# A change to a kernel

A Trainium2 kernel in raw Bass. Each change is traced through the code before it is run; then its result is given, and at the end why.

## The inputs

From the reference program:

~~~python
D_MODEL = 2048
BATCH = 1
SEQ = 256
DEPTH = 2
DEC_BATCH = 8
DEC_SEQ = 8
PAST_LEN = 2048
PAGE_SIZE = 128
M_HEADS = 8
M_DQK = D_MODEL // (2 * M_HEADS)
M_DV = D_MODEL // M_HEADS
M_CHUNK = 64
GATE_CAP = 15.0
H_DK = 128
H_HEADS = D_MODEL // H_DK
H_DV = D_MODEL // H_HEADS
H_FDIM = H_HEADS * H_DK
H_CHUNK = 32
FF_DIM = -(-8 * D_MODEL // (3 * 256)) * 256
N_MLSTM = (DEPTH + 1) // 2
N_HGRN = DEPTH // 2
M_IN = 2 * M_HEADS * M_DQK + 2 * M_HEADS * M_DV + 2 * M_HEADS
H_IN = 2 * H_FDIM + 2 * H_HEADS * H_DV
EPS = 1e-6
kernel_name = 'hybrid_mlstm_hgrn2_step'
_drawn_inputs = setup_inputs
def setup_inputs(seed: int = 0) -> dict:
    key = jax.random.key(seed)
    ks = jax.random.split(key, 24)
    nrm = jax.random.normal
    f32 = jnp.float32
    return {
        'x_prompt': nrm(ks[0], (BATCH, SEQ, D_MODEL), f32),
        'x_sample': nrm(ks[1], (DEC_BATCH, DEC_SEQ, D_MODEL), f32),
        'state_mlstm_C': 0.5 * nrm(ks[2], (N_MLSTM, DEC_BATCH, M_HEADS, M_DQK, M_DV), f32),
        'state_mlstm_n': jnp.abs(nrm(ks[3], (N_MLSTM, DEC_BATCH, M_HEADS, M_DQK), f32)),
        'state_mlstm_m': nrm(ks[4], (N_MLSTM, DEC_BATCH, M_HEADS), f32),
        'state_hgrn_S': 0.5 * nrm(ks[5], (N_HGRN, DEC_BATCH, H_HEADS, H_DK, H_DV), f32),
        'norm_mix_g': 1.0 + 0.02 * nrm(ks[6], (DEPTH, D_MODEL), f32),
        'norm_ffn_g': 1.0 + 0.02 * nrm(ks[7], (DEPTH, D_MODEL), f32),
        'norm_final_g': 1.0 + 0.02 * nrm(ks[8], (D_MODEL,), f32),
        'mlstm_w_in': nrm(ks[9], (N_MLSTM, D_MODEL, M_IN), f32) * D_MODEL ** -0.5,
        'mlstm_b_gates': jnp.concatenate([0.1 * nrm(ks[10], (N_MLSTM, M_HEADS), f32),
                                          3.0 + 3.0 * jax.random.uniform(ks[11], (N_MLSTM, M_HEADS), f32)], axis=-1),
        'mlstm_head_norm_g': 1.0 + 0.02 * nrm(ks[12], (N_MLSTM, M_HEADS * M_DV), f32),
        'mlstm_w_out': nrm(ks[13], (N_MLSTM, M_HEADS * M_DV, D_MODEL), f32) * (M_HEADS * M_DV) ** -0.5,
        'hgrn_w_in': nrm(ks[14], (N_HGRN, D_MODEL, H_IN), f32) * D_MODEL ** -0.5,
        'hgrn_lower_bounds': 0.1 * nrm(ks[15], (DEPTH, H_FDIM), f32),
        'hgrn_g_norm_g': 1.0 + 0.02 * nrm(ks[16], (N_HGRN, H_HEADS * H_DV), f32),
        'hgrn_w_out': nrm(ks[17], (N_HGRN, H_HEADS * H_DV, D_MODEL), f32) * (H_HEADS * H_DV) ** -0.5,
        'ffn_w_up': nrm(ks[18], (DEPTH, D_MODEL, 2 * FF_DIM), f32) * D_MODEL ** -0.5,
        'ffn_w_down': nrm(ks[19], (DEPTH, FF_DIM, D_MODEL), f32) * FF_DIM ** -0.5,
    }
def setup_inputs(seed=0):
    import zlib
    import numpy as np
    out = dict(_drawn_inputs(seed))
    spreads = {}
    factors = {'norm_final_g': 8.181,
     'mlstm_head_norm_g': 3.888,
     'hgrn_g_norm_g': 21.439,
     'norm_ffn_g': 2.93}
    for name, (base, spread) in spreads.items():
        noise = np.random.default_rng([zlib.crc32(name.encode()), seed]).standard_normal(out[name].shape)
        drawn = base * np.exp(spread * noise) if base else spread * noise
        out[name] = __import__('jax').numpy.asarray(drawn.astype(out[name].dtype))
    for name, factor in factors.items():
        out[name] = (out[name] * factor).astype(out[name].dtype)
    return out
~~~

## The kernel

This version passes the check below. Parts that the changes do not touch are left out, as marked.

~~~python
from contextlib import ExitStack
import concourse.bass as bass
from concourse import mybir
P = 128
D = 2048
KT = D // P
TP = 256
NB, TB = 8, 8
TS = NB * TB
T = TP + TS
ROW_GROUPS = 4
TW = T + TS
MH, MDV = 8, 256
# ... lines 14 to 21 left out
FAR = 1e30
# ... lines 23 to 28 left out
class Phase:
    def __init__(self, name, base, iters, per, k, ring, raw_before, weights, rows, columns, banks=2):
        self.name, self.base, self.iters, self.per, self.k = name, base, iters, per, k
        self.ring, self.raw_before, self.weights, self.rows, self.columns = ring, raw_before, weights, rows, columns
# ... lines 33 to 45 left out
class FirstTiles(Phase):
    ORDER = (0, 1, 2, 3, 4, 5, (0, 1), (2, 3), 6, 7)
    def __init__(self, name, base, raw_before, weights):
        super().__init__(name, base, 1, len(self.ORDER), KT, 3, raw_before, weights, weights.rearrange("(k p) m -> p k m", p=P), None)
    def small(self, s):
        return isinstance(self.ORDER[s], tuple)
# ... lines 52 to 63 left out
def plan(w_m_in, w_m_out, w_h_in, w_h_out, w_up, w_down):
    phases, raw = [], [0, 0, 0, 0]
    def add(name, iters, per, k, weights, row0, columns, ring=4, banks=2):
        rows = weights.rearrange("(k p) m -> p k m", p=P)[:, row0:row0 + k, :]
        base = phases[-1].end if phases else 0
        phases.append(Phase(name, base, iters, per, k, ring, list(raw), weights, rows, columns, banks))
        for slot in range(ring):
            raw[slot] += iters * per // ring
    def project(name, weights):
        base = phases[-1].end
        phases.append(FirstTiles(name + "_first", base, list(raw), weights))
        for s in range(phases[-1].per):
            raw[phases[-1].slot(s)] += 1
        add(name, 2, 4, KT, weights, 0, [((8 + s) * P, 4 * P) for s in range(4)])
        phases[-1].first_tile = 8
    def ffn(layer):
        for g, (first, n) in enumerate(GROUPS):
# ... lines 81 to 83 left out
    q, k, v, o = 0, MH * P, 2 * MH * P, 2 * MH * P + MH * MDV
    add("m_in", MH, 6, KT, w_m_in, 0,
        [(k, P), (v, MDV), (v + P, MDV), (q, P), (o, MDV), (o + P, MDV)], ring=3)
# ... lines 87 to 92 left out
def need(engine, semaphore, value):
    if not isinstance(value, int) or value > 0:
        engine.wait_ge(semaphore, value)
def trunk(nc, x_prompt, x_sample, C_in, n_in, m_in, S_in, norm_mix_g, norm_ffn_g, norm_final_g,
# ... lines 97 to 102 left out
    with ExitStack() as ctx:
        ctx.enter_context(nc.allow_non_contiguous_dma(reason="64 stabilisers and 16 biases, one word each"))
        def sb(name, shape, dt=F32):
            return ctx.enter_context(nc.sbuf_tensor(name, shape, dt))
        def sem(name):
            return ctx.enter_context(nc.semaphore(name))
# ... lines 109 to 112 left out
        g_lo = sb("g_lo", [P, KT, T], F32R)
# ... lines 114 to 117 left out
        ones = sb("ones", [P, P])
        tree_mask = sb("tree_mask", [P, len(LEVELS), 3 * 32], I8)
        own_group = sb("own_group", [P, ROW_GROUPS, 32], I8)
        seq_mask = sb("seq_mask", [P, NB])
        half_mask = sb("half_mask", [P, 2])
# ... lines 123 to 129 left out
        eps_col = sb("eps_col", [P, 1])
        n_cols = sb("n_cols", [P, NB, MH])
        n_new = sb("n_new", [P, (NB + 1) * MH])
        gate_cols = sb("gate_cols", [P, 3, 3, MH])
        spread = sb("spread", [P, NB + TS])
        gate_bias = sb("gate_bias", [40, 2])
        m0 = sb("m0", [MH, NB])
# ... lines 137 to 142 stand in the diff
                self.at = at
            def __call__(self, *shape, parts=P):
                n = 1
                for d in shape:
                    n *= d
                assert self.at + n <= ARENA, (self.at, n)
                v = arena[0:parts, self.at:self.at + n]
                self.at += n
# ... lines 151 to 153 left out
        def group(g):
            return slice(32 * g, 32 * g + 32)
# ... lines 156 to 161 left out
        def packed(v):
            return v.rearrange("p (g w) -> p g w", g=4)
# ... lines 164 to 168 left out
        NROWS = T + NB + TS + TW
        R_DECAY, R_INTER, R_EM = T, T + NB, T + NB + TS
        top = Carve(ARENA - (TP + P + TS))
        penal = top(TP + P + TS)
        n_stage = penal[0:(NB + 1) * MH, 0:P]
        rows_main = g_hi[:, KT - 2:, :].rearrange("p a t -> p (a t)")[:, 0:R_EM]
        head_rows = g_lo[:, KT - 2, 0:P]
        carve = Carve()
        x_tok = carve(3, D)
        vec_rows = carve(P, parts=7 * KT)
        bound_rows = carve(P, parts=2 * KT)
        n_rows = carve(P, parts=TS)
# ... lines 181 to 185 left out
        sq_diag = square.rearrange("p a t -> p (a t)")[:, 0:TP + TS]
        tree = carve(len(LEVELS), P)
        row_pick, wg = carve(40), carve(KT, 2 * MH)
        assert carve.at <= ARENA - (TP + P + TS)
        gate_parts = sumsq
        carve = Carve()
        carve.at = 2 * TW + 2 * TW + 2 * T
        z_gate, t_gate, row_b = carve(T), carve(T), carve(T)
        row_a, row_w = carve(TW), carve(TW)
        sum_restart, max_restart = carve(T), carve(T)
        rows8 = carve(NROWS, parts=MH)
        carve = Carve()
# ... lines 198 to 206 stand in the diff
        n_kept, n_head = carve(NB), carve(NB)
# ... lines 208 to 214 stand in the diff
        q_far = carve(SEG)
        at_q1 = carve.at - SEG - T + P
        q_across = arena[:, at_q1:at_q1 + 2 * (T - P)].rearrange("p (a s) -> p a s", a=2)[:, :, 0:SEG]
        hk, k0, hi_T = (carve(TW) for _ in range(3))
        k_exp = h_logf
        at_pairs = carve.at
        pairs = [carve(level_width(l)) for l in LEVELS]
# ... lines 222 to 228 left out
        S = carve(NB, P)
# ... lines 230 to 235 left out
        assert after_levels.at <= at_pairs + sum(level_width(l) for l in LEVELS)
        carve = Carve()
        fa, f_sig, f_full = carve(2, T), carve(2, T), carve(2, T)
        fu = carve(T)
        carve = Carve()
        y_tok = carve(3, D)
        y_T = carve(2, T)
        y_end = carve.at
        assert y_end <= ARENA - (TP + P + TS)
        bank = [ctx.enter_context(nc.psum_tensor(f"bank{i}", [P, 512], F32)) for i in range(8)]
        MX = bank[2:8]
# ... lines 247 to 251 left out
        squares_out = [v[:, 7:14, :].rearrange("p a t -> p (a t)")[:, half * D // 2:(half + 1) * D // 2]
                       for v in (g_hi, g_lo) for half in range(2)]
# ... lines 254 to 256 left out
        NEW_C, NEW_S = (0, 2, 3, 5), (0, 1, 2, 3)
        raw_landed = [sem(f"raw_landed{i}") for i in range(4)]
        passed = sem("passed")
        hi_done, lo_done = sem("hi_done"), sem("lo_done")
        gemm_done, evac_done = sem("gemm_done"), sem("evac_done")
        X_PARTS = ((0, 2), (2, 6), (6, 11), (11, KT))
        x_landed = [sem(f"x_landed{i}") for i in range(len(X_PARTS))]
        mix_landed, gains_landed, vectors_landed, wg_landed = (sem(n + "_landed") for n in ("mix", "gains", "vectors", "wg"))
        ones_ready, consts_ready, masks_ready = sem("ones_ready"), sem("consts_ready"), sem("masks_ready")
        x_turned, cols_turned, cols_kept = sem("x_turned"), sem("cols_turned"), sem("cols_kept")
        zeros_ready, wg_ready = sem("zeros_ready"), sem("wg_ready")
        x_kept_dve, x_kept_act = sem("x_kept_dve"), sem("x_kept_act")
        lb_diff, lb_exp = sem("lb_diff"), sem("lb_exp")
        gate_parts_done, gate_parts_kept, gates_done = sem("gate_parts_done"), sem("gate_parts_kept"), sem("gates_done")
        rows_hi, rows_ready = sem("rows_hi"), sem("rows_ready")
        gates_scaled, gates_capped, gates_summed, gates_exp = sem("gates_scaled"), sem("gates_capped"), sem("gates_summed"), sem("gates_exp")
        sq_cols_ready, sq_diag_ready = sem("sq_cols_ready"), sem("sq_diag_ready")
        rows_turned, rows_kept, m_stored = sem("rows_turned"), sem("rows_kept"), sem("m_stored")
        x_done, x_hi_done, x_sq_done, x_lo_done = sem("x_done"), sem("x_hi_done"), sem("x_sq_done"), sem("x_lo_done")
        sumsq_ready, sum_done, rstd_ready = sem("sumsq_ready"), sem("sum_done"), sem("rstd_ready")
        m_row, m_turned, m_kept, m_expo, m_weights = sem("m_row"), sem("m_turned"), sem("m_kept"), sem("m_expo"), sem("m_weights")
        m_den, m_ratio, m_oturned = sem("m_den"), sem("m_ratio"), sem("m_oturned")
# ... lines 279 to 285 stand in the diff
        g_gsig, g_scaled = sem("g_gsig"), sem("g_scaled")
        g_fsig, g_f, g_logf = sem("g_fsig"), sem("g_f"), sem("g_logf")
        g_sums, g_exps = sem("g_sums"), sem("g_exps")
        g_diff, g_pairexp = [sem(f"g_diff{i}") for i in range(3)], [sem(f"g_pairexp{i}") for i in range(3)]
        g_pair, g_keys, g_turned, g_levels = sem("g_pair"), sem("g_keys"), sem("g_turned"), sem("g_levels")
        g_ikept, g_kkept, g_ihalf, g_o, g_rstd, g_oturned = (sem("g_" + n) for n in ("ikept", "kkept", "ihalf", "o", "rstd", "oturned"))
        g_Sp = sem("g_Sp")
        g_S, g_full, g_hi_done, g_gated = sem("g_S"), sem("g_full"), sem("g_hi_done"), sem("g_gated")
        S_landed, S_stored = sem("S_landed"), sem("S_stored")
        f_a, f_sig_done, f_hidden = sem("f_a"), sem("f_sig_done"), sem("f_hidden")
        y_gained, y_turned, y_kept = sem("y_gained"), sem("y_turned"), sem("y_kept")
        y_scaled_dve, y_scaled_act, y_stored = sem("y_scaled_dve"), sem("y_scaled_act"), sem("y_stored")
# ... lines 298 to 304 left out
        def load_tile(sp, ph, it, s):
            n = ph.base + it * ph.per + s
            base, step = ph.columns[s]
            column = base + it * step if isinstance(it, int) else sp.snap(base + it * step)
            freed = n - 3 + 1
            need(sp, lo_done, 2 * freed if isinstance(it, int) else sp.snap(2 * freed))
            if not isinstance(it, int):
# ... lines 312 to 314 left out
        def half_of(ph, s, half):
            return slice(half * ph.blocks(s) * P // 2, (half + 1) * ph.blocks(s) * P // 2)
# ... lines 317 to 327 left out
        def split_low(dve, ph, it, s, parts=(0, 1)):
            n = ph.base + it * ph.per + s
            for half in parts:
                part = half_of(ph, s, half)
                dve.wait_ge(hi_done, 2 * n + half + 1)
                dve.tensor_tensor(split_into(w_lo, h_lo, ph, s)[:, part], raw[:, ph.slot(s), part],
                                  split_into(w_hi, h_hi, ph, s)[:, part].bitcast(F32), ALU.subtract).then_inc(lo_done, 1)
# ... lines 335 to 345 left out
        def small_tile(pe, ph, s, outs):
            pe.wait_ge(lo_done, 2 * (ph.base + s + 1))
            for t, out in enumerate(outs):
                for i in range(2):
                    c = slice((2 * i + t) * P, (2 * i + t + 1) * P)
# ... lines 351 to 353 left out
                    pe.matmul(out, tile_hi, g_lo[:, k, :], start=False, stop=False)
# ... lines 355 to 373 left out
        def x_tile_dve(dve, r, j, parity, first):
            if NORM_GAIN[r] is not None:
                dve.wait_ge(x_hi_done, r * KT + j + 1)
                dve.scalar_tensor_tensor(h_lo[:, bass.ds(j, 1), :], x[:, bass.ds(j, 1), :],
                                         gains[:, bass.ds(NORM_GAIN[r] + j, 1)],
                                         h_hi[:, bass.ds(j, 1), :].bitcast(F32),
                                         ALU.mult, ALU.subtract).then_inc(x_lo_done, 1)
# ... lines 381 to 391 left out
        def norm_pe(pe, r):
            pe.wait_ge(sumsq_ready, (r + 1) * KT)
            pe.matmul(MX[5][:, 0:T], ones[:, :], sumsq, start=True, stop=True).then_inc(sum_done, 1)
# ... lines 395 to 442 left out
        def _(pool):
# ... lines 444 to 447 left out
            pool.affine_select(out=ident[:, :], in_=ones[:, :], pattern=[[-1, P]], compare_op=ALU.is_equal,
                               fill=0.0, base=0, channel_multiplier=1).then_inc(ones_ready, 1)
# ... lines 450 to 462 left out
            pool.affine_select(out=penal[:, 0:TP], in_=penal[:, 0:TP], pattern=[[1, TP]], compare_op=ALU.is_ge,
                               fill=FAR, base=0, channel_multiplier=-1)
# ... lines 465 to 467 left out
            pool.affine_select(out=tail, in_=tail, pattern=[[TB, NB], [1, TB]], compare_op=ALU.is_ge,
                               fill=FAR, base=0, channel_multiplier=-1)
            pool.affine_select(out=seq_mask[:, :], in_=seq_mask[:, :], pattern=[[-TB, NB]], compare_op=ALU.is_ge,
                               fill=0.0, base=0, channel_multiplier=1)
            starts = [[-80, 2], [-32, 2], [-TB, 2]]
            pool.affine_select(out=quarters, in_=quarters, pattern=starts, compare_op=ALU.is_ge,
                               fill=0.0, base=0, channel_multiplier=1)
            pool.drain()
            pool.affine_select(out=quarters, in_=quarters, pattern=[[-step, n] for step, n in starts], compare_op=ALU.is_ge,
                               fill=0.0, base=TB - 1, channel_multiplier=-1)
            pool.affine_select(out=seq_mask[:, :], in_=seq_mask[:, :], pattern=[[TB, NB]], compare_op=ALU.is_ge,
                               fill=0.0, base=TB - 1, channel_multiplier=-1)
            pool.affine_select(out=tail, in_=tail, pattern=[[-TB, NB], [0, TB]], compare_op=ALU.is_ge,
                               fill=FAR, base=0, channel_multiplier=1)
# ... lines 482 to 488 left out
            levels = [(tree[:, i, :].rearrange("p (n h r) -> p n h r", h=2, r=l)[:, :, 1, :], P // (2 * l), l)
                      for i, l in enumerate(LEVELS[1:])]
# ... lines 491 to 495 left out
            for v, n, l in levels:
                pool.affine_select(out=v, in_=v, pattern=[[-2 * l, n], [0, l]], compare_op=ALU.is_ge,
                                   fill=0.0, base=0, channel_multiplier=1)
            pool.affine_select(out=diag, in_=diag, pattern=[[-1, P]], compare_op=ALU.is_equal,
                               fill=0.0, base=0, channel_multiplier=1)
            pool.affine_select(out=own_group[:, :, :], in_=own_group[:, :, :], pattern=[[-32, ROW_GROUPS], [0, 32]],
                               compare_op=ALU.is_ge, fill=0.0, base=0, channel_multiplier=1)
            pool.drain()
            for v, n, l in levels:
                pool.affine_select(out=v, in_=v, pattern=[[2 * l, n], [0, l]], compare_op=ALU.is_ge,
                                   fill=0.0, base=l - 1, channel_multiplier=-1)
            pool.affine_select(out=own_group[:, :, :], in_=own_group[:, :, :], pattern=[[32, ROW_GROUPS], [0, 32]],
                               compare_op=ALU.is_ge, fill=0.0, base=31, channel_multiplier=-1)
            pool.drain()
            for j in range(1, ROW_GROUPS):
# ... lines 511 to 516 left out
            pool.affine_select(out=sample, in_=sample, pattern=[[0, len(LEVELS)], [0, 32]], compare_op=ALU.is_ge,
                               fill=0.0, base=TS - 1, channel_multiplier=-1).then_inc(masks_ready, 1)
# ... lines 519 to 521 left out
            pool.dma_start(m_prompt[0].rearrange("a h -> h a"), row_m[0:MH, TP - 1:TP]).then_inc(m_stored, 16)
            pool.dma_start(m_out[0].rearrange("b h -> h b"), row_m[0:MH, TP + TB - 1:T:TB]).then_inc(m_stored, 16)
            pool.wait_ge(m_stored, 32)
            def store_C(h):
                pool.wait_ge(m_C1, h + 1)
                apart(pool)
                at = h
                pool.dma_start(C_dst[bass.ds(at, 1)], C).then_inc(C_stored, 16)
                pool.dma_start(C_prompt[0, 0, bass.ds(at, 1)], C_p).then_inc(C_stored, 16)
# ... lines 531 to 537 left out
            pool.dma_start(n_out[0].rearrange("b h c -> (b h) c"), n_stage[0:TS, :]).then_inc(n_stored, 16)
            pool.dma_start(n_prompt[0, 0], n_stage[TS:TS + MH, :]).then_inc(n_stored, 16)
# ... lines 540 to 542 left out
            def store_S(h):
                pool.wait_ge(g_S, h + 1)
                apart(pool)
                at = h
                pool.dma_start(S_dst[bass.ds(at, 1)], S).then_inc(S_stored, 16)
                pool.dma_start(S_prompt[0, 0, bass.ds(at, 1)], S_p).then_inc(S_stored, 16)
# ... lines 549 to 555 left out
        def _(act):
# ... lines 557 to 574 left out
            for at, out in enumerate(squares_out):
                b, half = divmod(at, 2)
                last = act.activation(out, x_tok[:, b, half * D // 2:(half + 1) * D // 2], ACT.Square,
                                      accum_out=sq_cols[:, at:at + 1])
# ... lines 579 to 581 left out
            def gate_rows():
# ... lines 583 to 590 left out
                act.activation(t_gate[32:32 + MH], t_gate[32:32 + MH], ACT.Ln, bias=ones[32:32 + MH, 0:1]).then_inc(gates_capped, 1)
# ... lines 592 to 595 left out
                act.activation(rows8[:, R_EM:R_EM + TP], row_m[0:MH, 0:TP], ACT.Exp, scale=-1.0)
                act.activation(in_quarters(rows8[:, R_EM + TP:]), packed(row_m[0:MH, TP:T]), ACT.Exp, scale=-1.0)
# ... lines 598 to 601 left out
            def m2(h):
                act.wait_ge(m_turned, h + 1)
                need(act, m_C1, h)
                act.activation(k_tok, MX[2][:, 0:3 * P].rearrange("p (a b) -> p a b", a=3), ACT.Copy)
                act.wait_ge(m_expo, h + 1)
                act.activation(spread[:, :], MX[0][:, T:T + NB + TS], ACT.Copy).then_inc(m_kept, 1)
                act.activation(att[:, 0:TP + P], att[:, 0:TP + P], ACT.Exp, scale=-1.0)
                act.activation(in_quarters(att[:, TP + P:]), in_quarters(att[:, TP + P:]), ACT.Exp, scale=-1.0).then_inc(m_weights, 1)
# ... lines 610 to 616 stand in the diff
                act.wait_ge(m_den, h + 1)
                for b in range(3):
                    last = act.activation(hs_tok[:, b, :], NUMERATORS[b][:, 0:MDV], ACT.Square, accum_out=sums[:, b:b + 1])
                last.then_inc(m_sq, 1)
                act.wait_ge(m_ratio, h + 1)
                act.activation(m_rs, sums, ACT.Ln, scale=1.0 / MDV, bias=eps_col[:, :])
                act.drain()
                act.activation(m_rs, m_rs, ACT.Exp, scale=-0.5).then_inc(m_rstd, 1)
# ... lines 625 to 647 left out
            def keep_y(j, parity):
# ... lines 649 to 651 left out
                at = j * P if isinstance(j, int) else act.snap(j * P)
                act.activation(y_tok[:, 0:2, bass.ds(at, P)], tile[:, 0:TP].rearrange("p (b c) -> p b c", b=2), ACT.Copy)
                act.activation(y_tok[0:TS, 2:3, bass.ds(at, P)],
                               tile[0:TS, TP:TP + P].rearrange("p (b c) -> p b c", b=1), ACT.Copy).then_inc(y_kept, 1)
# ... lines 656 to 673 left out
            def ffn(layer, r_in, r_out):
                pairs = 0
                for g, (first, n) in enumerate(GROUPS):
# ... lines 677 to 815 left out
        def _(dve):
# ... lines 817 to 831 left out
            for j in range(KT):
                dve.wait_ge(x_hi_done, j + 1)
                need(dve, x_kept_act, (j + 1) // 2)
                dve.scalar_tensor_tensor(h_lo[:, j, :], TURNED[j % 5][:, 0:T], gains[:, j:j + 1], h_hi[:, j, :].bitcast(F32),
                                         ALU.mult, ALU.subtract).then_inc(x_lo_done, 1)
# ... lines 837 to 848 left out
            dve.scalar_tensor_tensor(raw[0:TS, 3, :], x_tok[0:TS, 2, :], 1.0, x_tok[0:TS, 2, :], ALU.mult, ALU.mult,
                                     accum_out=sq_cols[0:TS, 4:5])
# ... lines 851 to 856 left out
            for b, n in enumerate((P, P, TS)):
# ... lines 858 to 860 left out
            def gate_rows():
# ... lines 862 to 864 left out
                for v, fill in ((sum_restart, 0.0), (max_restart, -FAR)):
                    dve.memset(v[0:MH, 0:1], fill)
                    dve.memset(v[0:MH, TP:T:TB], fill)
                dve.wait_ge(cols_turned, 2)
                dve.tensor_copy(bound_cols[:, 2:4, :], bank[3][:, 0:2 * KT].rearrange("p (l k) -> p l k", l=2))
                dve.tensor_copy(n_cols[:, :, :], bank[3][:, 2 * KT:2 * KT + TS].rearrange("p (b h) -> p b h", b=NB))
# ... lines 871 to 881 left out
                for l in range(2):
                    last = dve.tensor_tensor(bound_cols[:, l, :], bound_cols[:, 2 + l, :], bounds[:, 0, :], ALU.subtract)
# ... lines 884 to 897 left out
                dve.tensor_tensor(row_a[0:MH, 0:T], row_a[0:MH, 0:T], row_b[0:MH], ALU.subtract)
                dve.drain()
                dve.tensor_copy(row_m[0:MH], row_a[0:MH, 0:T])
                dve.tensor_copy(row_a[0:MH, T:TW], row_a[0:MH, TP:T])
                dve.drain()
                dve.tensor_scalar(row_m[0:MH, 0:1], row_a[0:MH, 0:1], 0.0, None, ALU.max)
                dve.tensor_tensor(row_m[0:MH, TP:T:TB], row_a[0:MH, TP:T:TB], m0[:, :], ALU.max)
                dve.drain()
                M = rows8[:, 0:T]
                dve.tensor_tensor_scan(M, max_restart[0:MH], row_m[0:MH], 0.0, ALU.add, ALU.max)
                dve.drain()
                M_seq = M[:, TP:T].rearrange("p (b t) -> p b t", b=NB)
                M_end = M_seq[:, :, TB - 1:TB]
                dve.tensor_tensor(row_m[0:MH], row_b[0:MH], M, ALU.add)
                dve.tensor_scalar(row_w[0:MH, 0:TP], row_a[0:MH, 0:TP], M[:, TP - 1:TP], None, ALU.subtract)
                dve.tensor_tensor(row_w[0:MH, TP:T].rearrange("p (b t) -> p b t", b=NB),
                                  row_a[0:MH, TP:T].rearrange("p (b t) -> p b t", b=NB),
                                  M_end.to_broadcast((MH, NB, TB)), ALU.subtract)
                dve.tensor_tensor(row_w[0:MH, T:TW].rearrange("p (b t) -> p b t", b=NB),
                                  row_a[0:MH, T:TW].rearrange("p (b t) -> p b t", b=NB),
                                  M_end.to_broadcast((MH, NB, TB)), ALU.subtract)
                dve.tensor_tensor(rows8[:, R_DECAY:R_INTER], m0[:, :], M[:, TP + TB - 1:T:TB], ALU.subtract)
                dve.tensor_tensor(rows8[:, R_INTER:R_EM].rearrange("p (b t) -> p b t", b=NB),
                                  m0[:, :].rearrange("p (b a) -> p b a", a=1).to_broadcast((MH, NB, TB)), M_seq,
                                  ALU.subtract).then_inc(gates_summed, 1)
            def lower_bounds():
# ... lines 924 to 933 left out
                dve.tensor_tensor(bounds[:, 0, :], bounds[:, 0, :], bound_cols[:, 2, :], ALU.subtract)
                dve.drain()
                dve.tensor_scalar(bounds[:, 1, :], bounds[:, 0, :], -1.0, 1.0, ALU.mult, ALU.add)
            def keep_gate_columns():
                dve.wait_ge(rows_turned, 1)
                turned = MX[1][:, 0:3 * 3 * MH].rearrange("p (w b h) -> p w b h", w=3, b=3)
                dve.tensor_copy(gate_cols[:, :, :, :], turned).then_inc(rows_kept, 1)
                dve.wait_ge(rows_hi, 1)
# ... lines 942 to 948 stand in the diff
            def evac_scaled(out, b, scale=None, cols=slice(0, T)):
                src = bank[b][:, cols]
                if scale is None:
                    return dve.tensor_tensor(out, src, rstd[:, cols], ALU.mult)
                return dve.scalar_tensor_tensor(out, src, scale, rstd[:, cols], ALU.mult, ALU.mult)
            def evac_twice(out, b, scale=None):
                evac_scaled(out[:, 0:T], b, scale)
                return evac_scaled(out[:, T:TW], b, scale, slice(TP, T))
# ... lines 957 to 965 left out
            def m1(h):
                need(dve, m_turned, h)
                dve.tensor_scalar(head_rows, ones[:, :], head_of_row[:, bass.ds(h, 1)], None, ALU.mult).then_inc(m_row, 1)
            def m2(h):
                dve.wait_ge(m_turned, h + 1)
                for out, src, blk in ((slice(0, TP), slice(0, TP), 0), (slice(TP, TP + P), slice(P, TP), 1)):
                    dve.scalar_tensor_tensor(att[:, out], MX[0][:, src], gate_cols[:, 0, blk, bass.ds(h, 1)],
                                             penal[:, out], ALU.subtract, ALU.max)
                dve.scalar_tensor_tensor(in_quarters(att[:, TP + P:]), packed(MX[0][:, TP:T]), gate_cols[:, 0, 2, bass.ds(h, 1)],
                                         packed(penal[:, TP + P:]), ALU.subtract, ALU.max).then_inc(m_expo, 1)
# ... lines 976 to 982 stand in the diff
                dve.tensor_copy(n_head.rearrange("p (b a) -> p b a", a=1), n_cols[:, :, bass.ds(h, 1)])
                dve.tensor_tensor(one_by_one(q_old), by_group(qT[:, TP:T]), by_group(spread[:, NB:]), ALU.mult).then_inc(m_qw, 1)
            def m5(h):
                dve.wait_ge(m_scores, h + 1)
# ... lines 987 to 996 stand in the diff
                    b = sequence(g, u)
                    last = dve.scalar_tensor_tensor(C[:, b, :], C[:, b, :], spread[:, b:b + 1],
                                                    MX[NEW_C[g]][:, u * MDV:(u + 1) * MDV], ALU.mult, ALU.add)
                return last
            def m6(h):
                dve.wait_ge(m_num, h + 1)
                for b in range(3):
                    last = dve.tensor_copy(den[:, b:b + 1], NUMERATORS[b][:, MDV:MDV + 1])
# ... lines 1005 to 1008 left out
                dve.tensor_tensor(den.rearrange("p (b a) -> p b a", a=1), den.rearrange("p (b a) -> p b a", a=1),
                                  gate_cols[:, 2, :, bass.ds(h, 1)], ALU.max)
# ... lines 1011 to 1020 left out
                for b in range(3):
                    last = dve.tensor_scalar(hs_tok[:, b, :], NUMERATORS[b][:, 0:MDV], den_inv[:, b:b + 1], None, ALU.mult)
                last.then_inc(m_hs, 1)
                dve.wait_ge(m_new0, h + 1)
                need(dve, C_stored, 32 * h)
                dve.tensor_copy(C_p, MX[4][:, 0:MDV])
                dve.tensor_copy(n_new[:, bass.ds(h + NB * MH, 1)], MX[4][:, MDV:MDV + 1])
                dve.tensor_tensor(n_kept.rearrange("p (b a) -> p b a", a=1), n_cols[:, :, bass.ds(h, 1)],
                                  spread[:, 0:NB].rearrange("p (b a) -> p b a", a=1), ALU.mult)
                dve.drain()
                dve.tensor_tensor(n_new[:, 0:NB * MH].rearrange("p (b h) -> p b h", b=NB)[:, :, bass.ds(h, 1)],
                                  n_kept.rearrange("p (b a) -> p b a", a=1),
                                  MX[4][:, MDV + 8:MDV + 8 + NB].rearrange("p (b a) -> p b a", a=1), ALU.add).then_inc(m_Cp, 1)
            def m7(h):
                dve.wait_ge(m_oturned, h + 1)
                dve.wait_ge(m_sig, h + 1)
                for i in range(2):
                    dve.scalar_tensor_tensor(g_hi[:, bass.ds(h * 2 + i, 1), :], M_TURNED[i][:, 0:T].rearrange("p (a t) -> p a t", a=1),
                                             gains[:, bass.ds(GAIN_M + i + h * 2, 1)], oT[:, i:i + 1, :], ALU.mult, ALU.mult)
                for i in range(2):
# ... lines 1041 to 1051 stand in the diff
                new_C(2)
                new_C(3).then_inc(m_C1, 1)
            def m_body(it, before):
                for s in range(6):
                    split_low(dve, M_IN, it, s)
                    if s == 0:
                        m_evac(before, 5)
                        m6(before)
# ... lines 1060 to 1084 left out
            def x_evac(ph, r, it, s):
# ... lines 1086 to 1091 left out
                if r is not None:
                    dve.wait_ge(evac_done, ph.base + n + 1)
                    dve.sem_inc(x_done, 1)
                    x_tile_dve(dve, r, j, s % 2, isinstance(j, int) and j == 0)
# ... lines 1096 to 1139 left out
            def ffn(layer, r_in, previous, behind_first=None):
                for g, (first, n) in enumerate(GROUPS):
                    up, down = by_name[f"up{layer}{g}"], by_name[f"down{layer}{g}"]
                    pairs = layer * (FF // P) + first
                    def evac(it, s):
# ... lines 1145 to 1159 left out
                        dve.tensor_tensor(g_lo[:, bass.ds(pair, 1), :], f_full[:, u:u + 1, :],
                                          g_hi[:, bass.ds(pair, 1), :].bitcast(F32), ALU.subtract).then_inc(f_hidden, 1)
# ... lines 1162 to 1177 left out
            def m_end0():
                dve.wait_ge(m_stored, 32)
# ... lines 1180 to 1195 left out
            def keep_normalisers():
                dve.wait_ge(n_turned, 1)
                dve.tensor_copy(n_stage, MX[0][0:(NB + 1) * MH, 0:P]).then_inc(n_done, 1)
# ... lines 1199 to 1312 left out
            def h10(h):
                dve.wait_ge(g_hi_done, h + 1)
                dve.tensor_tensor(g_lo[:, bass.ds(h, 1), :], h_y.rearrange("p (a t) -> p a t", a=1),
                                  g_hi[:, bass.ds(h, 1), :].bitcast(F32), ALU.subtract).then_inc(g_gated, 1)
# ... lines 1317 to 1388 left out
            for part in range(2):
                c = slice(part * D // 2, (part + 1) * D // 2)
                if part == 1:
                    dve.wait_ge(y_kept, KT)
                for b, n in ((0, P), (2, TS)):
# ... lines 1394 to 1396 left out
        def _(pe):
# ... lines 1398 to 1411 left out
            for j in range(KT):
                if j == X_PARTS[1][0]:
                    multiply_zeros(8, bank[1])
                for q, (j0, j1) in enumerate(X_PARTS):
# ... lines 1416 to 1423 left out
                for b, n in enumerate((P, P, TS)):
# ... lines 1425 to 1430 left out
            def gate_products(first, end):
# ... lines 1432 to 1435 left out
                for k in range(first, end):
                    last = pe.matmul(MX[0][32 * (k % 4):32 * (k % 4) + 2 * MH, 0:T], wg[:, k, :], x[:, k, :], start=(k < 4), stop=(k >= KT - 4),
                                     skip_group_check=True)
                return last
            def beside_second_tile(k):
# ... lines 1441 to 1445 left out
                if k == 11:
                    pe.wait_ge(sq_diag_ready, 1)
                    for b, n in enumerate((P, P, TS)):
                        last = pe.matmul(MX[5][:, b * P:b * P + n], ones[:, :], sq_diag[:, b * P:b * P + n], start=True, stop=True)
# ... lines 1450 to 1453 left out
                    pe.transpose(bank[3][:, 2 * KT:2 * KT + TS], n_rows, ident[0:TS, 0:TS])
# ... lines 1455 to 1480 left out
                turn(2, vT[:, 0, :])
                turn(3, vT[:, 1, :]).then_inc(m_vturned, 1)
            def m4(h):
                pe.wait_ge(m_expo, h + 1)
                pe.wait_ge(evac_done, M_IN.base + 6 * h + 4)
                pe.matmul(MX[0][:, 0:TP], kT[:, 0:P], qT[:, 0:TP], start=True, stop=True)
                pe.matmul(MX[0][:, TP:TP + P], kT[:, P:TP], qT[:, P:TP], start=True, stop=True)
                pe.matmul(MX[0][:, TP + P:TP + P + TS], kT[:, TP:TW], qT[:, TP:T], start=True, stop=True).then_inc(m_scores, 1)
# ... lines 1489 to 1496 stand in the diff
                pe.wait_ge(C_landed, 16 * (h + 1))
                for u in range(2):
                    for g in range(ROW_GROUPS):
                        pe.matmul(MX[5][group(g), 0:MDV], old_queries(q_old, g, u), C[:, 2 * g + u, :],
                                  start=(u == 0), stop=(u == 1), skip_group_check=True)
                for u in range(2):
                    for g in range(ROW_GROUPS):
                        pe.matmul(MX[5][group(g), MDV:MDV + 1], old_queries(q_old, g, u), n_head[:, 2 * g + u:2 * g + u + 1],
                                  start=False, stop=(u == 1), skip_group_check=True)
# ... lines 1506 to 1522 stand in the diff
                for i in range(2):
                    c = slice(i * P, (i + 1) * P)
                    for b in range(2):
                        pe.transpose(M_TURNED[i][:, b * P:(b + 1) * P], hs_tok[:, b, c], ident[:, :])
                    last = pe.transpose(M_TURNED[i][:, TP:TP + P].rearrange("p (u g r) -> p u g r", u=2, g=4), hs_tok[:, 2, c], picked_first)
                last.then_inc(m_oturned, 1)
                pe.wait_ge(m_vhalf, h + 1)
                need(pe, m_C1, h)
                new_C().then_inc(m_new1, 1)
# ... lines 1532 to 1551 left out
            def turn_y(j, parity):
                pe.wait_ge(y_gained, j + 1)
                need(pe, y_kept, j - 1)
                for b, n in enumerate((P, P, TS)):
                    last = pe.transpose(MX[parity][0:n, b * P:(b + 1) * P], y_T[:, parity, b * P:b * P + n], ident[:, :])
                last.then_inc(y_turned, 1)
            def x_phase(ph, before_k, first_tile=0):
# ... lines 1559 to 1561 left out
                for s in range(first_tile, 4):
                    products(pe, ph, 0, s, g_hi, g_lo, before_k if s == 0 else between(0, s))
                with pe.Fori(1, ph.iters) as it:
                    for s in range(4):
                        products(pe, ph, it, s, g_hi, g_lo, between(it, s))
            def ffn(layer, r_in):
                for g, (first, n) in enumerate(GROUPS):
# ... lines 1569 to 1580 left out
            def first_rest(ph, gated, states_new, heads, small_outs):
                pe.wait_ge(gated, heads)
                for s in (4, 5):
                    products(pe, ph, 0, s, g_hi, g_lo, None, s % 2)
# ... lines 1585 to 1587 left out
                for s in (8, 9):
                    products(pe, ph, 0, s, g_hi, g_lo, None, s % 2)
            products(pe, M_FIRST, 0, 0, g_hi, g_lo, None, 0)
            m6(MH - 1)
            for s in range(1, 4):
                products(pe, M_FIRST, 0, s, g_hi, g_lo, None, s % 2)
            first_rest(M_FIRST, m_gated, m_C1, MH, [MX[i][:, 0:T] for i in (1, 4, 0, 2)])
            x_phase(M_OUT, None)
            pe.transpose(MX[0][0:(NB + 1) * MH, 0:P], n_new[:, :], ident[:, :]).then_inc(n_turned, 1)
            ffn(0, 1)
            def near_products(li, left, right):
                for b in range(near_width(li) // 32):
                    for j in range(ROW_GROUPS if b < 2 else 2):
                        c = slice(b * P + 32 * j, b * P + 32 * j + 32)
                        last = pe.matmul(LEVEL[li][group(j), 32 * b:32 * b + 32], left[:, c], right[:, c], start=True, stop=True)
                return last
            def turn_values(h):
# ... lines 1605 to 1609 left out
                for b, src in enumerate((k_last, k0[:, P:TP], k0[:, TP:TW])):
                    pe.transpose(K_TURNED[:, b * P:(b + 1) * P], src, ident[:, :])
                pe.matmul(ACROSS, k0[:, 0:P], q_across, start=True, stop=True).then_inc(g_turned, 1)
            def by_columns(h):
                pe.wait_ge(g_pair, h + 1)
                for a in range(2):
                    for j in range(2):
                        pe.matmul(FAR_LEVEL[group(j), a * SEG:(a + 1) * SEG], k_far[:, a, 32 * j:32 * j + 32],
                                  q0[:, a * P + SEG:(a + 1) * P], start=True, stop=True)
                for b in range(2):
                    for j in (0, 2):
                        c = b * P + 32 * j
                        pe.matmul(LEVEL[0][group(j), 32 * b:32 * b + 32], pairs[0][:, c:c + 32], pairs[0][:, c + 32:c + 64],
# ... lines 1623 to 1627 left out
                for u in range(2):
                    for g in range(ROW_GROUPS):
                        last = pe.matmul(OLD[group(g)], old_queries(hq_old, g, u), S[:, 2 * g + u, :],
                                         start=(u == 0), stop=(u == 1), skip_group_check=True)
                last.then_inc(g_levels, 1)
            def h7(h):
# ... lines 1634 to 1636 left out
                pe.matmul(out[:, 0:P], scores[:, 0:P], i_tok[:, 0, :], start=False, stop=True, skip_group_check=True)
                pe.matmul(out[:, P:TP], scores[:, P:TP], i_tok[:, 1, :], start=False, stop=False, skip_group_check=True)
                pe.matmul(out[:, P:TP], scores_far, i_tok[:, 0, :], start=False, stop=True, skip_group_check=True)
                pe.matmul(out[:, TP:TP + P], scores[:, TP:], i_tok[:, 2, :], start=False, stop=True, skip_group_check=True)
# ... lines 1641 to 1668 left out
            pe.wait_ge(masks_ready, 1)
# ... lines 1670 to 1673 left out
            def last_heads(tile, k):
                at = (tile, k)
# ... lines 1676 to 1718 left out
~~~

## The check

Each version is built for the chip and then run in the instruction-level simulator with its race detector on. The run must end, and the outputs must be finite and agree with the reference within bounds. A version can fail by a data race, a semaphore race, a deadlock, NaN or inf, wrong values, a read of memory that it has not written, or a refusal by the build. The simulator fills memory that was never written with NaN and refuses most reads of bytes that still belong to an earlier tile. The race detector takes semaphore waits and drains, with what follows from them, as order. Queue order serves between TensorE's matmuls and transposes, except in the row-tile case below; on another engine it does not order a compute instruction's write after an earlier compute instruction's read, whatever the distance. It also counts as data races, when nothing orders them, two engines on one PSUM bank and 32-partition quadrant, reads included; two matmuls from different row tiles of one tiling mode into one bank and quadrant; and two Pool instructions in which different Q7 cores both read or both write the same 16 partitions, the cores being counted from each operand's start partition. A wait on an engine's compute instruction covers its earlier compute instructions. Most reads of SBUF or PSUM bytes last written under another tensor's name are refused, padding included.

## Change 1, to the kernel above

~~~diff
--- before.py
+++ after.py
@@ -137,6 +137,11 @@
         head_of_row = sb("head_of_row", [P, MH])
         GAIN_MIX, GAIN_FFN, GAIN_FINAL, GAIN_M, GAIN_H = (0, KT), (2 * KT, 3 * KT), 4 * KT, 5 * KT, 6 * KT
         ARENA = 9392
+        VW = MDV + 2
+        PARTS_AT, PARTS = 4976, 2 * (3 * VW + 3 * P + TP + 2 * P) + 2 * MDV + NB
+        with ExitStack() as same_place:
+            same_place.enter_context(nc.sbuf_tensor("below_parts", [P, PARTS_AT], F32))
+            parts = same_place.enter_context(nc.sbuf_tensor("parts", [P, PARTS], F32R))
         arena = sb("arena", [P, ARENA])
         class Carve:
             def __init__(self, at=0):
@@ -198,9 +203,6 @@
         kT, qT = carve(TW), carve(T)
         vT, oT = carve(2, TW), carve(2, T)
         k_tok = carve(3, P)
-        v_tok = carve(3, MDV + 1)
-        wk = carve(3, P)
-        v_half = carve(2 * MDV)
         att = carve(TP + 2 * P)
         C_p = carve(MDV)
         hs_tok = carve(3, MDV)
@@ -208,7 +210,18 @@
         den, den_inv, den_inv2, sums, m_rs = (carve(3) for _ in range(5))
         row_m = carve(T)
         q_old = carve(2 * (P + TB))
-        assert carve.at <= ARENA - (TP + P + TS), carve.at
+        assert carve.at <= PARTS_AT, carve.at
+        assert PARTS_AT + PARTS <= ARENA - (TP + P + TS), PARTS
+        v_hi, v_lo = (parts[:, i * 3 * VW:(i + 1) * 3 * VW].rearrange("p (a b) -> p a b", a=3) for i in range(2))
+        in_parts_at = 6 * VW
+        wk_hi, wk_lo = (parts[:, in_parts_at + i * 3 * P:in_parts_at + (i + 1) * 3 * P].rearrange("p (a b) -> p a b", a=3)
+                        for i in range(2))
+        in_parts_at += 6 * P
+        att_hi, att_lo = (parts[:, in_parts_at + i * (TP + 2 * P):in_parts_at + (i + 1) * (TP + 2 * P)] for i in range(2))
+        in_parts_at += 2 * (TP + 2 * P)
+        v_half_lo = parts[:, in_parts_at:in_parts_at + 2 * MDV]
+        seq_mask_r = parts[:, in_parts_at + 2 * MDV:]
+        v_half_hi = g_lo[:, KT - 2:, :].rearrange("p a t -> p (a t)")[:, P:P + 2 * MDV]
         C = raw[:, 3, :].rearrange("p (b v) -> p b v", b=NB)
         carve = Carve()
         hf, hg, hg_sig, hq, h_logf, hA, q_exp, q0 = (carve(T) for _ in range(8))
@@ -279,7 +292,7 @@
         m_wk, m_vturned, m_vkept, m_qw = sem("m_wk"), sem("m_vturned"), sem("m_vkept"), sem("m_qw")
         m_scores, m_att, m_num, m_hs = sem("m_scores"), sem("m_att"), sem("m_num"), sem("m_hs")
         m_sq, m_sig, m_rstd, m_gated = sem("m_sq"), sem("m_sig"), sem("m_rstd"), sem("m_gated")
-        m_new0, m_new1, m_vhalf = sem("m_new0"), sem("m_new1"), sem("m_vhalf")
+        m_new0, m_new1, m_vhalf, m_vlo = sem("m_new0"), sem("m_new1"), sem("m_vhalf"), sem("m_vlo")
         m_Cp, m_C0, m_C1 = sem("m_Cp"), sem("m_C0"), sem("m_C1")
         C_landed, C_stored = sem("C_landed"), sem("C_stored")
         n_turned, n_done, n_stored = sem("n_turned"), sem("n_done"), sem("n_stored")
@@ -610,7 +623,7 @@
             def m4(h):
                 act.wait_ge(m_vturned, h + 1)
                 for i in range(2):
-                    last = act.activation(v_tok[:, :, i * P:(i + 1) * P],
+                    last = act.activation(v_hi[:, :, i * P:(i + 1) * P],
                                           MX[2 + i][:, 0:3 * P].rearrange("p (a b) -> p a b", a=3), ACT.Copy)
                 last.then_inc(m_vkept, 1)
             def m6(h):
@@ -942,7 +955,11 @@
                 dve.tensor_tensor(rows_main[32:32 + MH], rows8[:, 0:R_EM], rows_main[0:MH].bitcast(F32),
                                   ALU.subtract).then_inc(rows_ready, 1)
                 dve.drain()
-                dve.memset(v_tok[:, :, MDV:MDV + 1], 1.0)
+                dve.wait_ge(masks_ready, 1)
+                dve.tensor_copy(seq_mask_r, seq_mask[:, :])
+                for v, fill in ((v_hi, 1.0), (v_lo, 0.0)):
+                    for c, value in ((MDV, fill), (MDV + 1, 0.0)):
+                        dve.tensor_scalar(v[:, :, c:c + 1], ones[:, 0:3].rearrange("p (a b) -> p a b", b=1), value, None, ALU.mult)
                 dve.memset(att[:, TP + P:], 0.0)
                 dve.memset(q_old, 0.0)
                 dve.drain()
@@ -976,7 +993,11 @@
             def m3(h):
                 dve.wait_ge(m_kept, h + 1)
                 for blk in range(3):
-                    last = dve.tensor_scalar(wk[:, blk, :], k_tok[:, blk, :], gate_cols[:, 1, blk, bass.ds(h, 1)], None, ALU.mult)
+                    dve.tensor_scalar(wk_hi[:, blk, :], k_tok[:, blk, :], gate_cols[:, 1, blk, bass.ds(h, 1)], None, ALU.mult)
+                dve.drain()
+                for blk in range(3):
+                    last = dve.scalar_tensor_tensor(wk_lo[:, blk, :], k_tok[:, blk, :], gate_cols[:, 1, blk, bass.ds(h, 1)],
+                                                    wk_hi[:, blk, :].bitcast(F32), ALU.mult, ALU.subtract)
                 last.then_inc(m_wk, 1)
             def m4(h):
                 dve.drain()
@@ -987,10 +1008,21 @@
                 dve.wait_ge(m_weights, h + 1)
                 dve.tensor_tensor(att[:, 0:TP + P], att[:, 0:TP + P], MX[0][:, 0:TP + P], ALU.mult)
                 dve.tensor_tensor(in_quarters(att[:, TP + P:]), in_quarters(att[:, TP + P:]),
-                                  packed(MX[0][:, TP + P:TP + P + TS]), ALU.mult).then_inc(m_att, 1)
+                                  packed(MX[0][:, TP + P:TP + P + TS]), ALU.mult)
+                dve.drain()
+                dve.tensor_copy(att_hi, att)
+                dve.drain()
+                dve.tensor_tensor(att_lo, att, att_hi.bitcast(F32), ALU.subtract).then_inc(m_att, 1)
                 dve.wait_ge(m_vkept, h + 1)
-                for u in range(2):
-                    last = dve.tensor_scalar(v_half[:, u * MDV:(u + 1) * MDV], v_tok[:, 2, 0:MDV], half_mask[:, u:u + 1], None, ALU.mult)
+                for i in range(2):
+                    last = dve.tensor_tensor(v_lo[:, :, i * P:(i + 1) * P], MX[2 + i][:, 0:3 * P].rearrange("p (a b) -> p a b", a=3),
+                                             v_hi[:, :, i * P:(i + 1) * P].bitcast(F32), ALU.subtract)
+                last.then_inc(m_vlo, 1)
+                dve.drain()
+                for v_part, v in ((v_half_hi, v_hi), (v_half_lo, v_lo)):
+                    for u in range(2):
+                        last = dve.tensor_scalar(v_part[:, u * MDV:(u + 1) * MDV], v[:, 2, 0:MDV].bitcast(F32),
+                                                 half_mask[:, u:u + 1], None, ALU.mult)
                 last.then_inc(m_vhalf, 1)
             def new_C(g):
                 for u in range(2):
@@ -1041,11 +1073,11 @@
                     dve.scalar_tensor_tensor(oT[:, i, :], M_TURNED[i][:, 0:T], gains[:, bass.ds(GAIN_M + i + h * 2, 1)], oT[:, i, :],
                                              ALU.mult, ALU.mult)
                 dve.drain()
+                dve.wait_ge(m_new1, h + 1)
                 for i in range(2):
                     last = dve.tensor_tensor(g_lo[:, bass.ds(h * 2 + i, 1), :], oT[:, i:i + 1, :],
                                              g_hi[:, bass.ds(h * 2 + i, 1), :].bitcast(F32), ALU.subtract)
                 last.then_inc(m_gated, 1)
-                dve.wait_ge(m_new1, h + 1)
                 new_C(0)
                 new_C(1).then_inc(m_C0, 1)
             def m8(h):
@@ -1489,8 +1521,14 @@
             picked_first = ident[:, :].rearrange("p (g u r) -> p u g r", g=4, u=2)
             picked = ident[:, :].rearrange("p (g r) -> p g r", g=4)[:, :, 0:PICKED]
             def new_C():
-                for g in range(ROW_GROUPS):
-                    last = pe.matmul(MX[NEW_C[g]][:, 0:2 * MDV], wk[group(g), 2, :], v_half[group(g), :], start=True, stop=True)
+                for i, (keys, values) in enumerate(((wk_hi, v_half_hi), (wk_hi, v_half_lo), (wk_lo, v_half_hi))):
+                    for g in range(ROW_GROUPS):
+                        last = pe.matmul(MX[NEW_C[g]][:, 0:2 * MDV], keys[group(g), 2, :], values[group(g), :],
+                                         start=(i == 0), stop=(i == 2))
+                return last
+            def in_parts(out, left, right, columns, start, stop, skip=False):
+                for i, (a, b) in enumerate(((left[0], right[0]), (left[0], right[1]), (left[1], right[0]))):
+                    last = pe.matmul(out, a[:, columns], b, start=start and i == 0, stop=stop and i == 2, skip_group_check=skip)
                 return last
             def old_states(h):
                 pe.wait_ge(m_qw, h + 1)
@@ -1506,17 +1544,19 @@
             def m5(h):
                 old_states(h)
                 pe.wait_ge(m_att, h + 1)
-                pe.wait_ge(m_vkept, h + 1)
-                pe.matmul(MX[2][:, 0:MDV + 1], att[:, 0:P], v_tok[:, 0, :], start=True, stop=True)
-                pe.matmul(MX[3][:, 0:MDV + 1], att[:, P:TP], v_tok[:, 0, :], start=True, stop=False)
-                pe.matmul(MX[3][:, 0:MDV + 1], att[:, TP:TP + P], v_tok[:, 1, :], start=False, stop=True)
-                pe.matmul(MX[5][:, 0:MDV + 1], att[:, TP + P:], v_tok[:, 2, :], start=False, stop=True,
-                          skip_group_check=True).then_inc(m_num, 1)
+                pe.wait_ge(m_vlo, h + 1)
+                weights = (att_hi, att_lo)
+                values = [(v_hi[:, blk, :], v_lo[:, blk, :]) for blk in range(3)]
+                in_parts(MX[2][:, 0:VW], weights, values[0], slice(0, P), True, True)
+                in_parts(MX[3][:, 0:VW], weights, values[0], slice(P, TP), True, False)
+                in_parts(MX[3][:, 0:VW], weights, values[1], slice(TP, TP + P), False, True)
+                in_parts(MX[5][:, 0:VW], weights, values[2], slice(TP + P, TP + 2 * P), False, True, True).then_inc(m_num, 1)
                 need(pe, m_gated, h)
                 pe.wait_ge(m_wk, h + 1)
-                for b in range(2):
-                    pe.matmul(MX[4][:, 0:MDV + 1], wk[:, b, :], v_tok[:, b, :], start=(b == 0), stop=(b == 1))
-                pe.matmul(MX[4][:, MDV + 8:MDV + 8 + NB], wk[:, 2, :], seq_mask[:, :], start=True, stop=True).then_inc(m_new0, 1)
+                for blk in range(2):
+                    in_parts(MX[4][:, 0:VW], (wk_hi[:, blk, :], wk_lo[:, blk, :]), values[blk], slice(0, P), blk == 0, blk == 1)
+                pe.matmul(MX[4][:, MDV + 8:MDV + 8 + NB], wk_hi[:, 2, :], seq_mask_r, start=True, stop=False)
+                pe.matmul(MX[4][:, MDV + 8:MDV + 8 + NB], wk_lo[:, 2, :], seq_mask_r, start=False, stop=True).then_inc(m_new0, 1)
             def m6(h):
                 pe.wait_ge(m_hs, h + 1)
                 pe.wait_ge(m_Cp, h + 1)
~~~

### Trace

1. Hunks in order.
- Arena set-up: `below_parts` and `parts` (F32R, 3860 words at word 4976) are opened and closed, then `arena` is placed there.
- M carve: `v_tok`, `wk` and `v_half` leave it, so everything after `k_tok` slides down. Views of `parts` are cut, and `v_half_hi` sits in `g_lo`.
- Semaphore `m_vlo` is added.
- ACT `m4` writes `v_hi`.
- `keep_gate_columns` fills `seq_mask_r` and columns 256 and 257 of `v_hi` and `v_lo`.
- DVE `m3` and `m5` write high and low parts of wk, att and v_half, and the low part of v.
- DVE `m7` waits `m_new1` earlier.
- PE `new_C`, `m5` and the MX[4] sums over `values` use three products each; the MX[4] sum with `seq_mask_r` uses two.

2. Sizes of `parts`. VW = 258. PARTS = 2·(774 + 384 + 256 + 256) + 512 + 8 = 3860. The views run 0–1548 (v), –2316 (wk), –3340 (att), –3852 (`v_half_lo`), –3860 (`seq_mask_r`), which is exact. 4976 + 3860 = 8836, and `penal` starts at 9392 − 448 = 8944. Both asserts about space can hold, and `penal` is untouched.

3. The M carve after the change, in words. T = 320, TW = 384.
- kT 0–384, qT –704, vT (2·384) –1472, oT (2·320) –2112.
- k_tok –2496, att –3008, C_p –3264, hs_tok –4032.
- n_kept and n_head –4048, the five threes –4063.
- row_m 4063–4383, q_old 4383–4655.
The assert `carve.at <= PARTS_AT` sees 4655 against 4976 and passes. Before the change v_tok 771, wk 384 and v_half 512 stood in front, so row_m was at 5730–6050.

4. Does the moved `row_m` meet a buffer that is alive beside it? The gate carve begins with `carve.at = 2 * TW + 2 * TW + 2 * T` = 2176. Then come:
- z_gate, t_gate, row_b to 3136; row_a, row_w to 3904.
- sum_restart 3904–4224, max_restart 4224–4544.
- rows8 (320 + 8 + 64 + 384 = 776) 4544–5320.
The old row_m at 5730 lay beyond all of these. The new one covers sum_restart[159:320] and max_restart[0:159], on the same partitions 0–7. The relation is max_restart[i] = row_m[i + 161] for i < 159.

5. Order of use in DVE `gate_rows`. The loop with `dve.memset(v[0:MH, 0:1], fill)` and `dve.memset(v[0:MH, TP:T:TB], fill)` puts −1e30 in max_restart columns 0, 256, 264 and so on; the fill of the other columns is left out. Later come `dve.tensor_copy(row_m[0:MH], row_a[0:MH, 0:T])`, a drain, the two max edits, a drain, and then:
`dve.tensor_tensor_scan(M, max_restart[0:MH], row_m[0:MH], 0.0, ALU.add, ALU.max)`.
The copy overwrites max_restart[0:159] before the scan reads it. All the lines between the copy and the scan are printed, and none rewrites max_restart. Drains order the accesses, so this is a clobber and not a race; both tensors are also the one name `arena`.

6. The scan by hand, prompt columns. The state should be max(state + 0, row_m[i]).
- i = 0: it should be row_m[0], with row_m[0] already at least 0. Now it is max(0 + row_m[161], row_m[0]).
- i = 1: max(row_m[162] + state, row_m[1]).
- i = 94: the addend is row_m[255].
- i = 158: the addend is row_m[319].
- i = 159 to 255: the addend is the intact one, so the inflated value stays.
- i = 256: the addend is −1e30, so the sample sequences restart correctly.
row_a is the input gate minus the running log-forget sum. Forget biases of 3 to 6 make that sum a few units to over ten below zero near t = 200, so the addends average several units. The state climbs to some hundreds, where the true maximum is about ten.

7. Where that goes. `row_m = row_b + M` feeds `m_prompt[0]` from column TP − 1, an output wrong by hundreds. `row_w = row_a − M[:, TP-1:TP]` makes the prompt key weights exp(−hundreds) = 0, so `C_prompt` and the prompt normaliser come out near zero. These are finite. In `m6`, the numerators, `den` and exp(−m) all underflow to 0 for late prompt tokens. Whether an inverse of 0 follows depends on lines 1011 to 1020, which are left out; a small constant there would keep it finite.

8. Other overlaps. q_old 4383–4655 meets rows8 from 4544, but `memset(q_old, 0.0)` follows `rows_turned`, the rows_hi subtract and a drain. v_hi's first 344 words meet rows8[432:776]; these are only the R_EM rows, and the parts writes come after `rows_turned` and the drain. Closed, as far as the printed readers show.

9. v parts. ACT writes `v_hi` from MX[2] and MX[3]; DVE reads the banks after `m_vkept`; PE `m5` overwrites them only after `m_vlo`. That closes the PSUM sharing. `wk_lo` is ordered after `wk_hi` by a drain, and `att_lo` likewise.

10. `v_half_hi` is g_lo chunks 14 and 15, words 128 to 640, beside `head_rows` at 0 to 128. Head 7 writes g_lo[14:16] in `m7`, and the moved `dve.wait_ge(m_new1, h + 1)` stands before it. The rewrite in m5(h+1) also follows that wait.

11. PSUM flags. MX[4]: the seq_mask group's start clears the bank's bits but not its data (the Trainium skill's PSUM page), and the 0:258 group is complete by then. The lo product then adds on columns whose bits are set. MX[5] column 257 has a clear bit after `old_states`, so it is overwritten. `new_C` gives each row tile its own bank.

12. Forecast. The one certain fault is the slide of row_m onto max_restart, met in `gate_rows` before any head. It breaks the prompt stabiliser on every schedule, with no race and no refusal. Wrong finite values rank first; NaN from a zero denominator is the possible alternative, resting on unseen lines.

Verdict before the run: it gives wrong values (chance of passing: 4 in 100).

### Result

The version produced NaN or inf.

~~~text
NonfiniteError: arena has 230 nonfinite elements, 59.895833333333336%
~~~

## Trying a fix

Steps 4 to 7 and 12 found this fault. The count 230 at 59.895833333333336% implies 384 elements, likely a three-column `[P, 3]` view such as `den_inv`. Its 230 bad entries fit inverses of underflowed denominators for late prompt tokens, the NaN-or-inf alternative in step 12.

~~~diff
--- before.py
+++ after.py
@@ -198,6 +198,7 @@
         z_gate, t_gate, row_b = carve(T), carve(T), carve(T)
         row_a, row_w = carve(TW), carve(TW)
+        carve.at += 2 * T
+        rows8 = carve(NROWS, parts=MH)
         sum_restart, max_restart = carve(T), carve(T)
-        rows8 = carve(NROWS, parts=MH)
         carve = Carve()
         kT, qT = carve(TW), carve(T)
~~~

`rows8` stays at 4544–5320, while the restart rows move to 5320–5960. Thus `row_m` at 4063–4383 meets no gate scratch, and the scan reads its intended addends. The new words lie in `x_tok` block 2, before its last 128-column chunk, and under `parts` bytes written only after the gates. The risks are a left-out early reader there, or a separate fault in the three-product sums that the NaN hid. Chance of passing: 68 in 100.

The patched version passed the check.

The pass confirms that separating the restart rows from `row_m` removes the fault; the patched version was not run on a chip. The patch cures it: `row_m` keeps the words 4063 to 4382, and the scan's addends no longer share them. It gives up no overlap and no part of the change, and adds no order. That no left-out line still needs the new words 5320 to 5959 of `x_tok` was a guess, which the check bore out.

## Why change 1 failed

Buffers carved from one arena may share words only when their lives do not cross. `max_restart` lives from its fill to `dve.tensor_tensor_scan(M, max_restart[0:MH], row_m[0:MH], 0.0, ALU.add, ALU.max)`, and `row_m` is the other operand of that scan, so the two may never overlap. The rule follows from the carves and the order of the program. Before the change, `v_tok`, `wk` and `v_half` stood in front of `row_m` and kept it beyond `rows8`; no assert compares the two carves. A chip would be harmed too: the overwrite is in the program's own addresses and order. Not run.

The trace in hindsight. Steps 3 to 6 reached the real cause and their numbers recount correctly. Step 12 went wrong by ranking finite wrong values first. Step 7 had already said that "the numerators, `den` and exp(−m) all underflow to 0 for late prompt tokens", and then left room for "a small constant there" to keep the inverse finite. No printed line adds such a constant: the printed floor of `den` is `gate_cols[:, 2, :, bass.ds(h, 1)]`, and `eps_col` serves `m_rs`. A zero in both operands of that maximum pointed to an infinite inverse, though the lines that take the inverse are left out.

"Late" in step 7 was also loose: if the counted view is `den_inv`, as is likely, the 230 entries are the 256 prompt tokens less 26, and the underflow starts near token 26, at an average addend of about four.

To carry over. When carves over one arena change size, recompute every later buffer's offset against the other carves alive beside it. When a clobber drives both a sum and its floor to zero, follow the value to its inverse before forecasting finite wrong values.
